# Attention's remaining-stick sums: later key blocks summed on GpSimd, split into high and low parts, and fed to fewer matmuls

A Trainium2 kernel in raw Bass, reviewed for correctness before it was run.

## The reference

~~~python
import jax, jax.numpy as jnp
from jax import lax
import numpy as np
D_MODEL = 1024
BATCH = 1
SEQ = 512
DEPTH = 2
ATT_HEAD_DIM = 64
ATT_DIM = D_MODEL // 2
ATT_HEADS = ATT_DIM // ATT_HEAD_DIM
Q_BLOCK = 128
CONV_DIM = D_MODEL // 2
CONV_WIDTH = 3
POOL_WINDOWS = (2, 4, 8, 16)
N_POOL_GROUPS = len(POOL_WINDOWS)
POOL_DIM = D_MODEL // 2
POOL_GROUP_DIM = POOL_DIM // N_POOL_GROUPS
N_BRANCHES = 3
BRANCH_DIM = D_MODEL // 2
IN_COLS = 3 * ATT_DIM + 3 * CONV_DIM + POOL_DIM + N_BRANCHES * D_MODEL
PEER_HEADS = 8
N_KEYS = 128
N_EXPERTS = N_KEYS * N_KEYS
PEER_QUERY_DIM = 256
PEER_HALF_DIM = PEER_QUERY_DIM // 2
PEER_TOPK = 16
PEER_TOKEN_CHUNK = 128
PLE_DIM = 256
RMS_EPS = 1e-6
kernel_name = "hybrid_stickbreak_conv_pool_peer"
def rmsnorm(x, g):
    xf = x.astype(jnp.float32)
    y = xf * lax.rsqrt(jnp.mean(xf * xf, axis=-1, keepdims=True) + RMS_EPS)
    return (y * g.astype(jnp.float32)).astype(x.dtype)
def stick_breaking_attention(q, k, v):
    b, h, s, dh = q.shape
    nb = s // Q_BLOCK
    scale = dh ** -0.5
    q_blocks = q.reshape(b, h, nb, Q_BLOCK, dh).transpose(2, 0, 1, 3, 4)
    k_pos = jnp.arange(s)
    def block(args):
        blk, q_blk = args
        q_pos = blk * Q_BLOCK + jnp.arange(Q_BLOCK)
        mask = k_pos[None, :] < q_pos[:, None]
        z = jnp.einsum('bhqd,bhkd->bhqk', q_blk, k).astype(jnp.float32) * scale
        log_beta = jax.nn.log_sigmoid(z)
        log_stay = jnp.where(mask, jax.nn.log_sigmoid(-z), 0.0)
        log_remain = lax.cumsum(log_stay, axis=3, reverse=True) - log_stay
        w = jnp.where(mask, jnp.exp(log_beta + log_remain), 0.0)
        return jnp.einsum('bhqk,bhkd->bhqd', w.astype(v.dtype), v)
    out = lax.map(block, (jnp.arange(nb), q_blocks))
    return out.transpose(1, 2, 0, 3, 4).reshape(b, h, s, dh)
def causal_short_conv(u, w):
    s = u.shape[1]
    up = jnp.pad(u, ((0, 0), (CONV_WIDTH - 1, 0), (0, 0)))
    return sum(w[j] * up[:, j:j + s] for j in range(CONV_WIDTH))
def causal_pool_mixer(u, pool_w):
    s = u.shape[1]
    pos = jnp.arange(s)
    outs = []
    for gi, win in enumerate(POOL_WINDOWS):
        ug = u[..., gi * POOL_GROUP_DIM:(gi + 1) * POOL_GROUP_DIM].astype(jnp.float32)
        cs = jnp.cumsum(ug, axis=1)
        shifted = jnp.pad(cs, ((0, 0), (win, 0), (0, 0)))[:, :s]
        count = jnp.minimum(pos + 1, win).astype(jnp.float32)
        pooled = (cs - shifted) / count[None, :, None] - ug
        outs.append(jnp.einsum('bsc,cd->bsd', pooled.astype(u.dtype), pool_w[gi]))
    return jnp.concatenate(outs, axis=-1)
def peer_ffn(xn, w_query, sub_keys, expert_u, expert_v):
    b, s, d = xn.shape
    q = jnp.einsum('bsd,dn->bsn', xn, w_query).reshape(b, s, PEER_HEADS, 2, PEER_HALF_DIM)
    scores = jnp.einsum('bshpc,hpkc->bshpk', q, sub_keys).astype(jnp.float32)
    half_vals, half_idx = lax.top_k(scores, PEER_TOPK)
    cand_vals = (half_vals[..., 0, :, None] + half_vals[..., 1, None, :]).reshape(
        b, s, PEER_HEADS, PEER_TOPK * PEER_TOPK)
    cand_idx = (half_idx[..., 0, :, None] * N_KEYS + half_idx[..., 1, None, :]).reshape(
        b, s, PEER_HEADS, PEER_TOPK * PEER_TOPK)
    top_vals, top_pos = lax.top_k(cand_vals, PEER_TOPK)
    expert_idx = jnp.take_along_axis(cand_idx, top_pos, axis=-1)
    gates = jax.nn.softmax(top_vals, axis=-1)
    n_chunks = (b * s) // PEER_TOKEN_CHUNK
    n_sel = PEER_HEADS * PEER_TOPK
    xc = xn.reshape(n_chunks, PEER_TOKEN_CHUNK, d)
    ic = expert_idx.reshape(n_chunks, PEER_TOKEN_CHUNK, n_sel)
    gc = gates.reshape(n_chunks, PEER_TOKEN_CHUNK, n_sel).astype(xn.dtype)
    def chunk(args):
        x_t, i_t, g_t = args
        u = jnp.take(expert_u, i_t, axis=0)
        act = jax.nn.gelu(jnp.einsum('ted,td->te', u, x_t)) * g_t
        return jnp.einsum('te,ted->td', act, jnp.take(expert_v, i_t, axis=0))
    return lax.map(chunk, (xc, ic, gc)).reshape(b, s, d)
def setup_inputs(seed: int = 0) -> dict:
    key = jax.random.key(seed)
    ks = jax.random.split(key, 20)
    def nrm(k, shape, scale):
        return jax.random.normal(k, shape, jnp.float32) * scale
    return {
        "x": nrm(ks[0], (BATCH, SEQ, D_MODEL), 1.0),
        "p": nrm(ks[1], (DEPTH, BATCH, SEQ, PLE_DIM), 1.0),
        "norm_mix": 1.0 + nrm(ks[2], (DEPTH, D_MODEL), 0.02),
        "w_in": nrm(ks[3], (DEPTH, D_MODEL, IN_COLS), D_MODEL ** -0.5),
        "q_norm": 1.0 + nrm(ks[4], (DEPTH, ATT_HEAD_DIM), 0.02),
        "k_norm": 1.0 + nrm(ks[5], (DEPTH, ATT_HEAD_DIM), 0.02),
        "conv_w": nrm(ks[6], (DEPTH, CONV_WIDTH, CONV_DIM), CONV_WIDTH ** -0.5),
        "pool_w": nrm(ks[7], (DEPTH, N_POOL_GROUPS, POOL_GROUP_DIM, POOL_GROUP_DIM), POOL_GROUP_DIM ** -0.5),
        "pool_scale": 1.0 + nrm(ks[8], (DEPTH, POOL_DIM), 0.02),
        "w_branch": nrm(ks[9], (DEPTH, N_BRANCHES, BRANCH_DIM, D_MODEL), BRANCH_DIM ** -0.5),
        "w_out": nrm(ks[10], (DEPTH, D_MODEL, D_MODEL), D_MODEL ** -0.5),
        "norm_ffn": 1.0 + nrm(ks[11], (DEPTH, D_MODEL), 0.02),
        "w_query": nrm(ks[12], (DEPTH, D_MODEL, PEER_HEADS * PEER_QUERY_DIM), D_MODEL ** -0.5),
        "sub_keys": nrm(ks[13], (DEPTH, PEER_HEADS, 2, N_KEYS, PEER_HALF_DIM), PEER_HALF_DIM ** -0.5),
        "expert_u": nrm(ks[14], (DEPTH, N_EXPERTS, D_MODEL), D_MODEL ** -0.5),
        "expert_v": nrm(ks[15], (DEPTH, N_EXPERTS, D_MODEL), PEER_HEADS ** -0.5),
        "norm_ple": 1.0 + nrm(ks[16], (DEPTH, D_MODEL), 0.02),
        "w_ple_gate": nrm(ks[17], (DEPTH, D_MODEL, D_MODEL), D_MODEL ** -0.5),
        "w_ple_proj": nrm(ks[18], (DEPTH, PLE_DIM, D_MODEL), PLE_DIM ** -0.5),
    }
def reference(x, p, norm_mix, w_in, q_norm, k_norm, conv_w, pool_w, pool_scale, w_branch,
              w_out, norm_ffn, w_query, sub_keys, expert_u, expert_v, norm_ple,
              w_ple_gate, w_ple_proj):
    b, s, _ = x.shape
    splits = np.cumsum([ATT_DIM, ATT_DIM, ATT_DIM, CONV_DIM, CONV_DIM, CONV_DIM, POOL_DIM])
    h = x
    for i in range(DEPTH):
        xn = rmsnorm(h, norm_mix[i])
        proj = jnp.einsum('bsd,dn->bsn', xn, w_in[i])
        q, k, v, cb, cc, cu, pu, gate_logits = jnp.split(proj, splits, axis=-1)
        def heads(t):
            return t.reshape(b, s, ATT_HEADS, ATT_HEAD_DIM).transpose(0, 2, 1, 3)
        qh = rmsnorm(heads(q), q_norm[i])
        kh = rmsnorm(heads(k), k_norm[i])
        att = stick_breaking_attention(qh, kh, heads(v))
        att = att.transpose(0, 2, 1, 3).reshape(b, s, ATT_DIM)
        conv = cb * causal_short_conv(cc * cu, conv_w[i])
        pool = causal_pool_mixer(pu, pool_w[i]) * pool_scale[i]
        branches = jnp.stack([att, conv, pool], axis=2)
        branch_d = jnp.einsum('bsjc,jcd->bsjd', branches, w_branch[i])
        gates = jax.nn.sigmoid(gate_logits.reshape(b, s, N_BRANCHES, D_MODEL))
        mixed = jnp.sum(gates * branch_d, axis=2)
        h = h + jnp.einsum('bsd,de->bse', mixed, w_out[i])
        h = h + peer_ffn(rmsnorm(h, norm_ffn[i]), w_query[i], sub_keys[i], expert_u[i], expert_v[i])
        ple_gate = jax.nn.sigmoid(jnp.einsum('bsd,de->bse', rmsnorm(h, norm_ple[i]), w_ple_gate[i]))
        h = h + ple_gate * jnp.einsum('bsr,rd->bsd', p[i], w_ple_proj[i])
    return h
_drawn_inputs = setup_inputs
def setup_inputs(seed=0):
    import zlib
    import numpy as np
    out = dict(_drawn_inputs(seed))
    spreads = {}
    factors = {'q_norm': 4.365, 'k_norm': 4.07, 'pool_scale': 2.696, 'norm_ple': 32.829}
    for name, (base, spread) in spreads.items():
        noise = np.random.default_rng([zlib.crc32(name.encode()), seed]).standard_normal(out[name].shape)
        drawn = base * np.exp(spread * noise) if base else spread * noise
        out[name] = __import__('jax').numpy.asarray(drawn.astype(out[name].dtype))
    for name, factor in factors.items():
        out[name] = (out[name] * factor).astype(out[name].dtype)
    return out
~~~

## The kernel before

This version passed the check below.

Parts that the change does not touch are left out, as marked.

~~~python
import concourse.bass as bass
from concourse import mybir
from contextlib import ExitStack, contextmanager
P = 128
D, SEQ, DEPTH = 1024, 512, 2
DC = D // P
DH, SCALE_ROOT = 64, 8.0
NBLK = SEQ // P
PAIRS = 4
GROUPS = 4
NB = 3
HP, NK, TOPK = 16, 128, 16
PH = HP // 2
SLOTS = PH * TOPK
EPS = 1e-6
RING, RAW, AHEAD = 8, 4, 4
EG = 4
NG = NK // EG
MT = 3
M = MT * P
N_MIX = 0
N_GATE = N_MIX + 8 * PAIRS
N_BR = N_GATE + NB * DC
N_OUT = N_BR + NB * DC // 2
N_QRY = N_OUT + DC
N_U = N_QRY + HP
N_V = N_U + NK
N_PT = N_V + NK
N_PLE = N_PT + 4
T = N_PLE + DC
assert T % RING == 0 and N_U % RING == 4 and N_V % RING == 4
EARLY = 15
LAST_E = 2 * (EARLY - 1)
X_ODD = N_U + EARLY * EG
X_END = X_ODD + 12 * (EARLY - 1)
assert X_END + 7 * EG == N_PT and NG == 2 * EARLY + 2
TURNS = ((12, 8), (12, 19), (9, 29))
HOT_E, POOL_E, LOOP_E, LAST_T = 36, 100, 100, 116
V_MIX = 0
V_BR = V_MIX + 8 * PAIRS
V_OUT = V_BR + NB * DC
V_QRY = V_OUT + DC
V_PA = V_QRY + HP
V_ADD = V_PA + DC // 2
V_PB = V_ADD + DC
V_ALL = V_PB + DC // 2
A_U = NB * DC
A_PLE = A_U + NK
A_ALL = A_PLE + DC
assert V_ALL % 4 == 0
C_GAIN = 0
C_QG = C_GAIN + DEPTH * 3 * DC
C_KG = C_QG + DEPTH
C_CW = C_KG + DEPTH
C_PS = C_CW + DEPTH * GROUPS * 3
C_WIN = C_PS + DEPTH * GROUPS
C_CNT = C_WIN + GROUPS
C_EPS = C_CNT + GROUPS * 16
C_QEPS = C_EPS + 1
NVEC = C_QEPS + 1
TB = 32
NTB = M // TB
QUADS = M // 4
HOT_END = HOT_E + 4 * NTB
HALF_Q = QUADS // 2
assert TB // 4 == DC and HOT_E + 2 * NTB == EARLY * EG and HOT_END < LOOP_E
DVE_LAYER, DVE_PAIR, DVE_TURN = 197, 11, 2
LOWEST = -3.0e38
class Steps:
    def __init__(self, eng, sem, passed):
        self.eng, self.sem, self.base, self.k, self.passed = eng, sem, 0, 0, passed
    def link(self, ins, apart=False):
        self.k += 1
        ins.then_inc(self.sem, 1)
# ... lines 75 to 85 left out
def trunk_kernel(nc, xT, stream, keys, vec, out):
    f32, f32r, u32 = mybir.dt.float32, mybir.dt.float32r, mybir.dt.uint32
    ALU, ACT, AX = mybir.AluOpType, mybir.ActivationFunctionType, mybir.AxisListType
    gate_table = nc.dram_tensor("gate_table", (NTB, P, NK * TB), f32, kind="Internal").ap()
    early = nc.dram_tensor("early", (P, NK, SEQ), f32, kind="Internal").ap()
# ... lines 91 to 98 left out
    KB = 1024
# ... lines 100 to 107 left out
    negones = sb("negones", o_c + 2048, [P, P])
    tri_r = sb("tri_r", o_c + 1536, [P, P], f32r)
    ones_r = sb("ones_r", o_c + 2048, [P, P], f32r)
    iota = sb("iota", o_c + 2560, [P, NK])
    vt = sb("vt", o_c + 3072, [P, NVEC])
    tailcol = sb("tailcol", o_c + 3712, [P, 1])
    tile0 = sb("tile0", o_c + 3744, [P, 1])
    raw = [sb(f"raw{i}", o_raw + 4 * KB * i, [P, 1024]) for i in range(RAW)]
    hi = [sb(f"hi{i}", o_ring + 8 * KB * i, [P, 1024], f32r) for i in range(RING)]
    lo = [sb(f"lo{i}", o_ring + 8 * KB * i + 4 * KB, [P, 1024], f32r) for i in range(RING)]
    xh = sb("xh", o_x, [P, DC, SEQ], f32r)
    xl = sb("xl", o_x + 16 * KB, [P, DC, SEQ], f32r)
    brh = sb("brh", o_x, [P, 2, GROUPS, SEQ], f32r)
    brl = sb("brl", o_x + 16 * KB, [P, 2, GROUPS, SEQ], f32r)
    sq = sb("sq", o_t + 39 * KB, [P, 2, SEQ])
    sqs = sb("sqs", o_t + 36 * KB, [P, SEQ])
    xt = sb("xt", o_t + 4 * KB, [P, 2, SEQ])
    rs = sb("rs", o_t + 8 * KB, [P, SEQ])
    attE = sb("attE", o_r, [P, NBLK, SEQ])
    attS = sb("attS", o_r + 8 * KB, [P, NBLK, SEQ])
    attW = sb("attW", o_r, [P, NBLK, SEQ])
    attSh = sb("attSh", o_r + 16 * KB, [P, NBLK, SEQ], f32r)
    attSl = sb("attSl", o_r + 8 * KB, [P, NBLK, SEQ], f32r)
    qb = sb("qb", o_r + 24 * KB, [P, SEQ])
    kb = sb("kb", o_r + 26 * KB, [P, SEQ])
    vb = sb("vb", o_r + 28 * KB, [P, NBLK, P])
    vT = sb("vT", o_r + 30 * KB, [P, SEQ])
    qrs = sb("qrs", o_t, [P, SEQ])
    ksq = sb("ksq", o_t + 2 * KB, [P, SEQ])
    ccb = sb("ccb", o_t + 4 * KB, [P, SEQ])
    uc = sb("uc", o_t + 6 * KB, [P, 2 + SEQ])
    pw = sb("pw", o_t + 8256, [P, 5, 16 + SEQ])
    pfirst = sb("pfirst", o_t + 8256 + 10560, [P, 16])
    pv = sb("pv", o_t, [P, SEQ])
    ph = sb("ph", o_r + 30 * KB, [P, SEQ], f32r)
    pl = sb("pl", o_t + 2 * KB, [P, SEQ], f32r)
    BR = sb("BR", o_b, [P, NB, GROUPS, SEQ])
    G3 = sb("G3", o_r, [P, NB, DC, SEQ])
    mh = sb("mh", o_r + 16 * KB, [P, DC, SEQ], f32r)
    ml = sb("ml", o_r + 32 * KB, [P, DC, SEQ], f32r)
    keyh = sb("keyh", o_r, [P, HP, NK], f32r)
# ... lines 149 to 152 left out
    SC = sb("SC", o_t, [P, NBLK, HP, NK])
# ... lines 154 to 170 left out
    LB = sb("LB", o_r + 24 * KB, [P, 2, 4, NK])
    RB = sb("RB", o_r + 28 * KB, [P, 2, 4, NK])
# ... lines 173 to 192 left out
    with ctx:
        bank = [ctx.enter_context(nc.psum_tensor(f"bank{i}", [P, SEQ], f32)) for i in range(8)]
        def sem(name):
            return ctx.enter_context(nc.semaphore(name))
# ... lines 197 to 200 left out
        tile_done = sem("tile_done")
        half_out = sem("half_out")
        vout_ready, turned_back = sem("vout_ready"), sem("turned_back")
        tail_ready, axpy_done = sem("tail_ready"), sem("axpy_done")
        h_in, vrow_in = [sem("h_in0"), sem("h_in1")], [sem(f"vrow_in{i}") for i in range(4)]
        v_out = sem("v_out")
        dve_evac = sem("dve_evac")
        act_evac = sem("act_evac")
        const_ready = sem("const_ready")
        passed = sem("passed")
        sq_ready, sq_used, root_ready = sem("sq_ready"), sem("sq_used"), sem("root_ready")
        xt_ready, xh_ready, xl_ready = sem("xt_ready"), sem("xh_ready"), sem("xl_ready")
        ple_added = sem("ple_added")
        qk_sq, qk_ssq, qk_root = sem("qk_sq"), sem("qk_ssq"), sem("qk_root")
        v_turned, v_ready = sem("v_turned"), sem("v_ready")
        z_ready, abs_ready, ln_ready, sp_ready = sem("z_ready"), sem("abs_ready"), sem("ln_ready"), sem("sp_ready")
        sp_masked, arg_ready, w_ready, w_masked = sem("sp_masked"), sem("arg_ready"), sem("w_ready"), sem("w_masked")
        sp_hi, sp_lo, signs_ready = sem("sp_hi"), sem("sp_lo"), sem("signs_ready")
        pv_ready, pv_taken = sem("pv_ready"), sem("pv_taken")
        pooled, pooled_hi, pooled_lo = sem("pooled"), sem("pooled_hi"), sem("pooled_lo")
        br_hi, br_lo, mix_ready, mix_hi, mix_lo = sem("br_hi"), sem("br_lo"), sem("mix_ready"), sem("mix_hi"), sem("mix_lo")
        keys_hi, keys_lo, qh_ready, scores_out, sc_ready = sem("keys_hi"), sem("keys_lo"), sem("qh_ready"), sem("scores_out"), sem("sc_ready")
        top_ready, ex_ready, slots_ready, turned, tabs_ready = sem("top_ready"), sem("ex_ready"), sem("slots_ready"), sem("turned"), sem("tabs_ready")
        hot_ready = sem("hot_ready")
        hot_used = sem("hot_used")
        staged = sem("staged")
        table_out = [sem("table_out0"), sem("table_out1")]
        gate_in = [sem("gate_in0"), sem("gate_in1")]
        early_in, early_out = [sem("early_in0"), sem("early_in1")], [sem("early_out0"), sem("early_out1")]
        a_ready, ah_ready, al_ready = sem("a_ready"), sem("ah_ready"), sem("al_ready")
        exp_ready, dve_step, pool_step = sem("exp_ready"), sem("dve_step"), sem("pool_step")
        block = ctx.enter_context(nc.Block())
        def apart(eng):
            eng.sem_inc(passed, 1)
        def number(l, k, i=0):
            return l * T + i * 8 + k, l * (T // RAW) + i * 2 + k // RAW
        def width(k):
            k = k % T
            return P if k < N_GATE and k % 8 == 7 else SEQ if k in (N_PT, N_PT + 1) else 1024
        @block.sync
        def _(sp):
# ... lines 242 to 265 left out
        def _(pool):
# ... lines 267 to 270 left out
            steps.link(pool.iota(iota[:, :], [[1, NK]], base=0, channel_multiplier=0,
                                 allow_small_or_imprecise_dtypes=True))
            steps.link(pool.iota(tailcol[:, :], [[1, 1]], base=M, channel_multiplier=1,
                                 allow_small_or_imprecise_dtypes=True))
            for r in (0, DH):
                steps.link(pool.memset(headones[r:r + DH, r:r + DH], 1.0))
            steps.link(pool.affine_select(out=ident[:, :], in_=ones[:, :], compare_op=ALU.is_equal, fill=0.0,
                                          base=0, pattern=[[-1, P]], channel_multiplier=1))
            pool.affine_select(out=negtri[:, :], in_=negones[:, :], compare_op=ALU.is_ge, fill=0.0,
                               base=0, pattern=[[-1, P]], channel_multiplier=1).then_inc(const_ready, 1)
            def keep_later(buf, sb_, done):
                d = buf[:, sb_, sb_ * P:(sb_ + 1) * P]
                pool.affine_select(out=d, in_=d, compare_op=ALU.is_gt, fill=0.0,
                                   base=0, pattern=[[1, P]], channel_multiplier=-1).then_inc(done, 1)
            with pool.Fori(0, DEPTH) as l:
                with pool.Fori(0, 2 * PAIRS) as h:
                    a = l * (8 * PAIRS) + h * 4
                    for i, s in enumerate(reversed(range(NBLK))):
                        pool.wait_ge(sp_ready, a + i + 1)
                        apart(pool)
                        keep_later(attS, s, sp_masked)
                    for i, s in enumerate(reversed(range(NBLK))):
                        pool.wait_ge(w_ready, a + i + 1)
                        apart(pool)
                        keep_later(attW, s, w_masked)
                def gather_squares(o):
                    pool.wait_ge(sq_ready, o * DC + 2)
                    pool.tensor_tensor(sqs[:, :], sq[:, 0, :], sq[:, 1, :], ALU.add).then_inc(sq_used, 2)
                    for c in range(2, DC - 1):
                        pool.wait_ge(sq_ready, o * DC + c + 1)
                        pool.wait_ge(sq_used, 2 + o * DC + c)
                        pool.tensor_tensor(sqs[:, :], sqs[:, :], sq[:, c % 2, :], ALU.add).then_inc(sq_used, 1)
                gather_squares(l * 3 + 1)
                def split(k, i=0):
                    n = l * T + i * 8 + k
                    pool.wait_ge(hi_split, n + 1)
                    pool.tensor_tensor(lo[k % RING][:, :], raw[k % RAW][:, :], hi[k % RING][:, :].bitcast(f32),
                                       ALU.subtract).then_inc(lo_split, 1)
                pool.wait_ge(lo_split, RAW + l * T + N_U + AHEAD)
                apart(pool)
# ... lines 311 to 335 left out
        def _(act):
# ... lines 337 to 344 left out
            def split(l, k, i=0):
# ... lines 346 to 348 left out
                act.wait_ge(tile_done, n + 1)
                act.activation(hi[k % RING][:, 0:w], raw[k % RAW][:, 0:w], ACT.Copy).then_inc(hi_split, 1)
            def square(l, k, c):
                if k == 0:
# ... lines 353 to 359 left out
            def norm(l, k):
# ... lines 361 to 364 left out
                for c in range(DC):
                    act.wait_ge(xt_ready, o * DC + c + 1)
                    act.activation(xh[:, c, :], xt[:, c % 2, :], ACT.Copy).then_inc(xh_ready, 1)
            for z in range(2):
                act.wait_ge(x_in[z], 16)
# ... lines 370 to 373 left out
            act.wait_ge(const_ready, 1)
            act.activation(tri_r[:, :], negtri[:, :], ACT.Copy).then_inc(signs_ready, 1)
            act.activation(ones_r[:, :], negones[:, :], ACT.Copy).then_inc(signs_ready, 1)
            act.wait_ge(vec_in, 16)
            with act.Fori(0, DEPTH) as l:
                norm(l, 0)
                with act.Fori(0, PAIRS) as b:
                    n0 = l * T + b * 8 + RING
                    s2 = l * (2 * PAIRS) + b * 2
                    act.wait_ge(tile_done, n0 + 1)
                    act.activation(ksq[:, :], bank[0][:, :], ACT.Square).then_inc(qk_sq, 1)
                    split(l, 4, b)
                    act.wait_ge(qk_ssq, s2 + 1)
                    act.activation(qrs[:, :], bank[2][:, :], ACT.Sqrt, bias=vt[:, C_QEPS:C_QEPS + 1])\
                       .then_inc(qk_root, 1)
                    act.wait_ge(tile_done, n0 + 2)
                    act.activation(ksq[:, :], bank[1][:, :], ACT.Square).then_inc(qk_sq, 1)
                    split(l, 5, b)
                    act.wait_ge(qk_ssq, s2 + 2)
                    act.activation(ksq[:, :], bank[3][:, :], ACT.Sqrt, scale=1.0 / DH, bias=vt[:, C_EPS:C_EPS + 1])\
                       .then_inc(qk_root, 1)
                    act.preload_act_table_set("natural_log_exp_and_others")
                    split(l, 6, b)
                    for h in range(2):
                        a = (s2 + h) * 4
                        for i, s in enumerate(reversed(range(NBLK))):
                            act.wait_ge(abs_ready, a + i + 1)
                            act.activation(attE[:, s, s * P:SEQ], attE[:, s, s * P:SEQ], ACT.Exp, scale=-1.0)\
                               .then_inc(exp_ready, 1)
                        for i, s in enumerate(reversed(range(NBLK))):
                            act.wait_ge(exp_ready, a + i + 1)
                            act.activation(attE[:, s, s * P:SEQ], attE[:, s, s * P:SEQ], ACT.Ln, bias=1.0)\
                               .then_inc(ln_ready, 1)
                        for i, s in enumerate(reversed(range(NBLK))):
                            act.wait_ge(sp_masked, a + i + 1)
                            act.activation(attSh[:, s, s * P:SEQ], attS[:, s, s * P:SEQ], ACT.Copy).then_inc(sp_hi, 1)
                        split(l, 7 if h == 0 else 9, b)
                        if h:
                            act.wait_ge(pooled, l * PAIRS + b + 1)
                            act.activation(ph[:, :], pv[:, :], ACT.Copy).then_inc(pooled_hi, 1)
                        for i, s in enumerate(reversed(range(NBLK))):
                            act.wait_ge(arg_ready, a + i + 1)
                            act.activation(attW[:, s, s * P:SEQ], bank[4 + s][:, s * P:SEQ], ACT.Exp)\
                               .then_inc(w_ready, 1)
                        split(l, 8 if h == 0 else 10, b)
                    split(l, 11, b)
                act.wait_ge(dve_evac, 4 + l * V_ALL + V_BR)
                apart(act)
                with act.Fori(0, NB) as j:
                    for m in range(DC):
                        act.wait_ge(tile_done, RING + l * T + N_GATE + j * 8 + m + 1)
                        act.activation(G3[:, bass.ds(j, 1), m, :].rearrange("p a t -> p (a t)"), bank[4 + m % 2][:, :],
                                       ACT.Sigmoid).then_inc(act_evac, 1)
                        split(l, N_GATE + m + AHEAD, j)
                for j in range(NB):
                    if j < 2:
                        act.wait_ge(tile_done, RING + l * T + N_BR)
                    else:
                        act.wait_ge(tile_done, RING + l * T + N_BR + DC // 2)
                    for c in range(GROUPS):
                        act.activation(brh[:, j % 2, c, :], BR[:, j, c, :], ACT.Copy).then_inc(br_hi, 1)
                    if j > 0:
                        for k in range(DC // 2):
                            split(l, N_BR + (j - 1) * (DC // 2) + k + AHEAD)
                for m in range(DC):
                    if m % 2 == 0:
                        split(l, N_BR + DC + m // 2 + AHEAD)
                    act.wait_ge(mix_ready, l * DC + m + 1)
                    act.activation(mh[:, m, :], G3[:, 0, m, :], ACT.Copy).then_inc(mix_hi, 1)
                for m in range(DC):
                    split(l, N_OUT + m + AHEAD)
# ... lines 445 to 449 left out
                act.wait_ge(keys_in, l * 16 + 16)
                act.activation(keyh[:, :, :], keyraw[:, :, :], ACT.Copy).then_inc(keys_hi, 1)
                def take_scores(l, i, k):
                    act.wait_ge(scores_out, l * HP + i * 8 + k + 1)
                    act.activation(SC[:, :, bass.ds(i * 8 + k, 1), :].rearrange("p c a k -> p c (a k)"),
                                   bank[2 + k % 2][:, :].rearrange("p (c k) -> p c k", k=NK), ACT.Copy)\
                       .then_inc(sc_ready, 1)
                with act.Fori(0, HP // 8) as i:
                    for k in range(8):
                        act.wait_ge(tile_done, RING + l * T + N_QRY + i * 8 + k + 1)
                        act.activation(qh[:, k % 2, :], bank[k % 2][:, :], ACT.Copy).then_inc(qh_ready, 1)
                        split(l, N_QRY + k + AHEAD, i)
                        if k:
# ... lines 463 to 479 left out
                def exponents(c):
                    act.wait_ge(top_ready, l * NBLK + c + 1)
                    act.activation(ex[:, :, :], ex[:, :, :], ACT.Exp).then_inc(ex_ready, 1)
                for e in range(HOT_E):
# ... lines 484 to 489 left out
                for part, row in enumerate((even(HOT_E), odd(EARLY * EG))):
                    with act.Fori(0, NTB // 4) as i:
                        for b in range(2):
                            act.wait_ge(table_out[b], l * (NTB * 8) + i * 16 + (part * NTB * 4 + 16))
                            for z in range(4):
                                for q in range(2):
# ... lines 496 to 501 left out
                                dense_gelu(N_U + HOT_E + part * 2 * NTB + e, i * 16 + (row + even(e)), i)
                            act.wait_ge(staged, 2 + l * QUADS + i * 16 + (part * HALF_Q + b * 8 + 8))
                            act.dma_start(gate_table[bass.ds(i * 2 + (part * NTB // 2 + b), 1), :, :]
                                          .rearrange("a p n -> (a p) n"),
# ... lines 506 to 518 left out
                def high(g, u):
                    act.wait_ge(a_ready, l * NG + g + 1)
                    act.activation(ah[:, u, :, :], af[:, :, :], ACT.Copy).then_inc(ah_ready, 1)
                for e in range(LAST_T, NK):
                    dense_gelu(N_U + e, e)
# ... lines 524 to 533 left out
                apart(act)
                def period(i, z, prep=True, ahead=True):
                    k0 = N_V + z * EG + AHEAD
                    split(l, k0, i)
# ... lines 538 to 569 left out
        def _(dve):
# ... lines 571 to 577 left out
            def split(l, k, i=0):
# ... lines 579 to 581 left out
                dve.tensor_tensor(lo[k % RING][:, 0:w], raw[k % RAW][:, 0:w],
                                  hi[k % RING][:, 0:w].bitcast(f32), ALU.subtract).then_inc(lo_split, 1)
            def inverse(l, k):
                dve.wait_ge(root_ready, l * 3 + k + 1)
# ... lines 586 to 610 left out
            with steps.loop(DEPTH, DVE_LAYER) as l:
                inverse(l, 0)
                norm(l, 0)
                dve.memset(uc[:, 0:2], 0.0)
                link(dve.memset(pw[:, :, 0:16], 0.0), True)
                with steps.loop(PAIRS, DVE_PAIR) as b:
                    n0 = l * T + b * 8 + RING
                    s1 = l * PAIRS + b
                    split(l, 4, b)
                    def taken(n):
                        dve.wait_ge(dve_evac, 4 + l * V_ALL + b * 8 + n)
                    dve.wait_ge(qk_root, s1 * 2 + 1)
                    link(dve.reciprocal(qrs[:, :], qrs[:, :]))
                    dve.scalar_tensor_tensor(qb[:, :], bank[0][:, :], vt[:, bass.ds(l + C_QG, 1)], qrs[:, :],
# ... lines 625 to 627 left out
                    dve.tensor_copy(vT[:, :], bank[4][:, :]).then_inc(dve_evac, 1)
                    dve.wait_ge(qk_root, s1 * 2 + 2)
                    link(dve.reciprocal(ksq[:, :], ksq[:, :]))
                    dve.scalar_tensor_tensor(kb[:, :], bank[1][:, :], vt[:, bass.ds(l + C_KG, 1)], ksq[:, :],
                                             ALU.mult, ALU.mult).then_inc(dve_evac, 1)
                    def softplus(h, meanwhile):
                        a = s1 * 8 + h * 4
                        for i, s in enumerate(reversed(range(NBLK))):
                            dve.wait_ge(z_ready, a + i + 1)
                            dve.tensor_scalar(attE[:, s, s * P:SEQ].bitcast(u32), bank[4 + s][:, s * P:SEQ].bitcast(u32),
                                              0x7FFFFFFF, None, ALU.bitwise_and).then_inc(abs_ready, 1)
                        if meanwhile is not None:
                            meanwhile()
                        for i, s in enumerate(reversed(range(NBLK))):
                            dve.wait_ge(ln_ready, a + i + 1)
                            dve.scalar_tensor_tensor(attS[:, s, s * P:SEQ], bank[4 + s][:, s * P:SEQ], 0.0,
                                                     attE[:, s, s * P:SEQ], ALU.max, ALU.add).then_inc(sp_ready, 1)
                        for i, s in enumerate(reversed(range(NBLK))):
                            dve.wait_ge(sp_hi, a + i + 1)
                            dve.tensor_tensor(attSl[:, s, s * P:SEQ], attS[:, s, s * P:SEQ],
                                              attSh[:, s, s * P:SEQ].bitcast(f32), ALU.subtract).then_inc(sp_lo, 1)
                    def turn_v():
                        dve.wait_ge(v_turned, s1 + 1)
                        dve.tensor_copy(vb[:, :, :].rearrange("p s c -> p (s c)"), bank[2][:, :]).then_inc(v_ready, 1)
                        split(l, 6, b)
                    def pool_tokens():
                        taken(4)
                        for w in range(GROUPS):
                            link(dve.tensor_tensor(pw[:, w + 1, 16:], pw[:, w, 16:], pw[:, w, 16 - (1 << w):16 + SEQ - (1 << w)],
                                                   ALU.add))
                        total = pw[:, bass.ds(b + 1, 1), :].rearrange("p a t -> p (a t)")
                        link(dve.scalar_tensor_tensor(pv[:, :], total[:, 16:], vt[:, bass.ds(b + C_WIN, 1)], pw[:, 0, 16:],
                                                      ALU.mult, ALU.subtract))
                        link(dve.tensor_tensor(pfirst[:, :], total[:, 16:32], vt[:, bass.ds(b * 16 + C_CNT, 16)], ALU.mult))
                        dve.tensor_tensor(pv[:, 0:16], pfirst[:, :], pw[:, 0, 16:32], ALU.subtract).then_inc(pooled, 1)
                    softplus(0, turn_v)
                    dve.wait_ge(tile_done, n0 + 4)
                    dve.tensor_copy(pw[:, 0, 16:], bank[0][:, :]).then_inc(dve_evac, 1)
                    split(l, 7, b)
                    dve.wait_ge(tile_done, n0 + 5)
# ... lines 668 to 671 left out
                    split(l, 9, b)
                    dve.wait_ge(pooled_hi, s1 + 1)
                    dve.tensor_tensor(pl[:, :], pv[:, :], ph[:, :].bitcast(f32), ALU.subtract).then_inc(pooled_lo, 1)
                    taken(5)
                    dve.wait_ge(tile_done, n0 + 6)
# ... lines 677 to 682 left out
                    for j in (1, 2):
                        link(dve.scalar_tensor_tensor(y, uc[:, j:j + SEQ], tap(j), y, ALU.mult, ALU.add))
                    split(l, 10, b)
                    dve.wait_ge(tile_done, n0 + 7)
                    dve.tensor_tensor(y, bank[1][:, :], y, ALU.mult).then_inc(dve_evac, 1)
                    dve.wait_ge(pv_ready, s1 + 1)
                    dve.tensor_copy(BR[:, 0, bass.ds(b, 1), :].rearrange("p a t -> p (a t)"), bank[3][:, :])\
                       .then_inc(pv_taken, 1)
# ... lines 691 to 703 left out
                def mixed_low(m):
                    dve.wait_ge(mix_hi, l * DC + m + 1)
                    dve.tensor_tensor(ml[:, m, :], G3[:, 0, m, :], mh[:, m, :].bitcast(f32), ALU.subtract).then_inc(mix_lo, 1)
                branch_low(0)
                for j in range(NB):
                    for m in range(DC):
# ... lines 710 to 721 left out
                        if j:
# ... lines 723 to 726 left out
                            else:
                                add.then_inc(mix_ready, 1)
                                if m:
                                    mixed_low(m - 1)
                mixed_low(DC - 1)
                for m in range(DC):
                    dve.wait_ge(tile_done, RING + l * T + N_OUT + m + 1)
                    dve.tensor_tensor(hT[:, m, :], hT[:, m, :], bank[m % 2][:, :], ALU.add).then_inc(dve_evac, 1)
                    split(l, N_OUT + m + AHEAD)
                inverse(l, 1)
                norm(l, 1)
                dve.wait_ge(keys_hi, l + 1)
                dve.tensor_tensor(keyl[:, :, :], keyraw[:, :, :], keyh[:, :, :].bitcast(f32), ALU.subtract).then_inc(keys_lo, 1)
                with dve.Fori(0, HP // 8) as i:
                    for k in range(8):
# ... lines 742 to 749 left out
                def select(c):
# ... lines 751 to 780 left out
                    for z, eq in ((0, eqi), (1, eqj)):
# ... lines 782 to 785 left out
                        link(dve.tensor_reduce(slot3[:, z, :, :], eq[:, :, :, :], AX.X, ALU.add))
                    dve.wait_ge(ex_ready, l * NBLK + c + 1)
                    link(dve.tensor_reduce(ssum[:, 0, :], ex[:, :, :], AX.X, ALU.add))
                    link(dve.reciprocal(ssum[:, 1, :], ssum[:, 0, :]))
# ... lines 790 to 838 left out
                def low(g, u):
                    dve.wait_ge(ah_ready, l * NG + g + 1)
                    dve.tensor_tensor(al[:, u, :, :], af[:, :, :], ah[:, u, :, :].bitcast(f32), ALU.subtract)\
                       .then_inc(al_ready, 1)
                def period(i, z, prep=True):
                    k0 = N_V + z * EG + AHEAD
                    if prep:
# ... lines 846 to 850 left out
                    for r in range(4):
                        dve.wait_ge(vrow_in[r], l * (SLOTS * 4) + i * 32 + (z * 16 + 16))
                        dve.wait_ge(axpy_done, l * SLOTS + i * 8 + (z * 4 + r + 1))
                        dve.scalar_tensor_tensor(acc[:, :], vrow[r][:, :], aval[:, z, r:r + 1], acc[:, :],
                                                 ALU.mult, ALU.add).then_inc(axpy_done, 1)
                        split(l, k0 + r, i)
                        if prep and r == 1:
# ... lines 858 to 877 left out
                def project(m):
                    if m < DC - 1:
                        dve.wait_ge(v_out, l * (DC - 1) + m + 1)
                    else:
                        dve.wait_ge(tile_done, RING + l * T + N_PLE)
                    dve.tensor_copy(pj[:, m, :], bank[(6 if m < DC // 2 else 4) + m % 2][:, :]).then_inc(dve_evac, 1)
                for m in range(DC // 2):
                    project(m)
                    split(l, N_PT + m + AHEAD)
                for c in range(DC):
                    dve.wait_ge(turned_back, l * DC + c + 1)
                    dve.tensor_tensor(hT[:, c, :], hT[:, c, :], bank[c % 4][:, :], ALU.add).then_inc(dve_evac, 1)
                project(DC // 2)
                inverse(l, 2)
# ... lines 892 to 894 left out
                for m in range(DC):
                    dve.wait_ge(act_evac, 2 + l * A_ALL + A_PLE + m + 1)
                    link(dve.tensor_tensor(pj[:, m, :], pj[:, m, :], ge[:, m % 2, :], ALU.mult))
                    dve.tensor_tensor(hT[:, m, :], hT[:, m, :], pj[:, m, :], ALU.add).then_inc(ple_added, 1)
                    split(l, N_PLE + m + AHEAD)
        @block.tensor
        def _(pe):
# ... lines 902 to 910 left out
            def dense(l, k, out_ap, mov, i=0, after=None, half=None):
                if half != 1:
                    pe.wait_ge(lo_split, RAW + l * T + i * 8 + k + 1)
                for c in range(DC) if half is None else range(half * DC // 2, (half + 1) * DC // 2):
                    if after is not None:
                        pe.wait_ge(after[0], after[1] + c + 1)
# ... lines 917 to 919 left out
            def norm_sum(l, k, c):
                pe.wait_ge(sq_ready, (l * 3 + k) * DC + c + 1)
                pe.matmul(bank[6][:, :], ones[:, :], sq[:, c % 2, :], start=c == 0, stop=c == DC - 1,
                          skip_group_check=True).then_inc(sq_used, 1)
            def last_sums(o):
                pe.wait_ge(sq_used, 2 + o * DC + DC - 1)
                pe.matmul(bank[6][:, :], ones[:, :], sqs[:, :], start=True, stop=False, skip_group_check=True)
                pe.wait_ge(sq_ready, o * DC + DC)
                pe.matmul(bank[6][:, :], ones[:, :], sq[:, 1, :], start=False, stop=True,
                          skip_group_check=True).then_inc(sq_used, 1)
            for c in range(DC):
                norm_sum(0, 0, c)
            pe.wait_ge(signs_ready, 2)
            with pe.Fori(0, DEPTH) as l:
                with pe.Fori(0, PAIRS) as b:
                    s1 = l * PAIRS + b
                    v0 = l * V_ALL + b * 8
                    def taken(n):
                        pe.wait_ge(dve_evac, v0 + 4 + n)
                    def mix(k, to, half=None):
                        dense(l, k, bank[to][:, :], (xh, xl), b, (xl_ready, l * 3 * DC) if k == 0 else None, half)
                    def ssq(z):
                        pe.wait_ge(qk_sq, s1 * 2 + z + 1)
                        pe.matmul(bank[2 + z][:, :], headones[:, :], ksq[:, :], start=True, stop=True).then_inc(qk_ssq, 1)
                    def scores(h):
                        r = h * DH
                        for s in reversed(range(NBLK)):
                            pe.matmul(bank[4 + s][:, s * P:SEQ], kb[r:r + DH, s * P:(s + 1) * P], qb[r:r + DH, s * P:SEQ],
                                      start=True, stop=True, skip_group_check=True).then_inc(z_ready, 1)
                    def remain(h):
                        a = s1 * 8 + h * 4
                        for i, s in enumerate(reversed(range(NBLK))):
                            pe.wait_ge(sp_lo, a + i + 1)
                            for j in range(s, NBLK):
                                for part in (attSh, attSl):
                                    ins = pe.matmul(bank[4 + s][:, j * P:SEQ], (tri_r if j == s else ones_r)[:, :],
                                                    part[:, j, j * P:SEQ], start=False, stop=True, skip_group_check=True)
                            ins.then_inc(arg_ready, 1)
                    def weigh(h):
                        r = h * DH
                        pe.wait_ge(w_masked, s1 * 8 + h * 4 + 4)
                        for s in range(NBLK):
                            ins = pe.matmul(bank[3][r:r + DH, s * P:SEQ], vb[:, s, r:r + DH], attW[:, s, s * P:SEQ],
                                            start=s == 0, stop=s == NBLK - 1, skip_group_check=True)
                        return ins
                    taken(-1)
                    mix(0, 0)
                    taken(0)
                    mix(1, 1)
                    ssq(0)
                    mix(2, 4, 0)
                    pe.wait_ge(pv_taken, s1 + 1)
                    ssq(1)
                    mix(2, 4, 1)
                    taken(1)
                    mix(3, 0)
                    taken(3)
                    scores(0)
                    for s in range(NBLK):
                        ins = pe.transpose(bank[2][:, s * P:(s + 1) * P], vT[:, s * P:(s + 1) * P], ident[:, :])
                    ins.then_inc(v_turned, 1)
# ... lines 981 to 983 left out
                    mix(5, 0, 0)
                    pe.wait_ge(v_ready, s1 + 1)
                    weigh(0)
                    scores(1)
# ... lines 988 to 991 left out
                    mix(6, 1, 1)
                    pe.wait_ge(pooled_lo, s1 + 1)
                    pe.wait_ge(lo_split, RAW + l * T + b * 8 + 8)
                    three(bank[2][:, :], (7, 0), ph[:, :], pl[:, :], True, True).then_inc(tile_done, 1)
                    weigh(1).then_inc(pv_ready, 1)
                with pe.Fori(0, NB) as j:
# ... lines 998 to 1000 left out
                for j in range(NB):
                    for m in range(DC):
# ... lines 1003 to 1006 left out
                        for c in range(GROUPS):
                            if m == 0:
                                pe.wait_ge(br_lo, (l * NB + j) * GROUPS + c + 1)
                            ins = three(bank[m % 2][:, :], (k % RING, (m % 2 * GROUPS + c) * P), brh[:, j % 2, c, :],
                                        brl[:, j % 2, c, :], c == 0, c == GROUPS - 1)
                        ins.then_inc(tile_done if m % 2 else half_out, 1)
                for m in range(DC):
                    pe.wait_ge(dve_evac, 4 + l * V_ALL + V_OUT + m - 1)
# ... lines 1015 to 1074 left out
                experts(LAST_T, NK - LAST_T)
                def values(i, z, first=False, last=False):
                    pe.wait_ge(al_ready, l * NG + i * 2 + z + 1)
                    for k in range(EG):
# ... lines 1079 to 1155 left out
def kernel(**inputs):
# ... lines 1157 to 1178 left out
    aps = [nc.dram_tensor(f"in_{k}", v.shape, mybir.dt.from_np(v.dtype), kind="ExternalInput").ap() for k, v in ins.items()]
    out = nc.dram_tensor("out_0", (P, DC, SEQ), mybir.dt.float32, kind="ExternalOutput").ap()
# ... lines 1181 to 1185 left out
~~~

## The change

In `remain(h)` each key block adds the negated sums of all later blocks with one pair of all-ones matmuls per later block. The change lets GpSimd add up the later blocks of `attS` once per head, into `laterS[1]` (blocks 2 and 3) and `laterS[0]` (blocks 1 to 3). ScalarE and VectorE split these sums into f32r high and low parts, and TensorE needs only one pair of all-ones matmuls for blocks 0 and 1. The new buffers sit in the unused lower triangles of `attE`/`attW` and `attSh`, so no SBUF is added.

~~~diff
--- before.py
+++ after.py
@@ -126,8 +126,11 @@
     attE = sb("attE", o_r, [P, NBLK, SEQ])
     attS = sb("attS", o_r + 8 * KB, [P, NBLK, SEQ])
     attW = sb("attW", o_r, [P, NBLK, SEQ])
     attSh = sb("attSh", o_r + 16 * KB, [P, NBLK, SEQ], f32r)
+    laterS = [sb("laterS0", o_r + 6 * KB, [P, 384]), sb("laterS1", o_r + 4 * KB, [P, 256])]
+    laterH = [sb("laterH0", o_r + 22 * KB, [P, 384], f32r), sb("laterH1", o_r + 20 * KB, [P, 256], f32r)]
+    laterL = [sb("laterL0", o_r + 6 * KB, [P, 384], f32r), sb("laterL1", o_r + 4 * KB, [P, 256], f32r)]
     attSl = sb("attSl", o_r + 8 * KB, [P, NBLK, SEQ], f32r)
     qb = sb("qb", o_r + 24 * KB, [P, SEQ])
     kb = sb("kb", o_r + 26 * KB, [P, SEQ])
     vb = sb("vb", o_r + 28 * KB, [P, NBLK, P])
@@ -215,8 +218,9 @@
         v_turned, v_ready = sem("v_turned"), sem("v_ready")
         z_ready, abs_ready, ln_ready, sp_ready = sem("z_ready"), sem("abs_ready"), sem("ln_ready"), sem("sp_ready")
         sp_masked, arg_ready, w_ready, w_masked = sem("sp_masked"), sem("arg_ready"), sem("w_ready"), sem("w_masked")
         sp_hi, sp_lo, signs_ready = sem("sp_hi"), sem("sp_lo"), sem("signs_ready")
+        later_ready, later_hi, later_lo = sem("later_ready"), sem("later_hi"), sem("later_lo")
         pv_ready, pv_taken = sem("pv_ready"), sem("pv_taken")
         pooled, pooled_hi, pooled_lo = sem("pooled"), sem("pooled_hi"), sem("pooled_lo")
         br_hi, br_lo, mix_ready, mix_hi, mix_lo = sem("br_hi"), sem("br_lo"), sem("mix_ready"), sem("mix_hi"), sem("mix_lo")
         keys_hi, keys_lo, qh_ready, scores_out, sc_ready = sem("keys_hi"), sem("keys_lo"), sem("qh_ready"), sem("scores_out"), sem("sc_ready")
@@ -288,8 +292,17 @@
                     for i, s in enumerate(reversed(range(NBLK))):
                         pool.wait_ge(sp_ready, a + i + 1)
                         apart(pool)
                         keep_later(attS, s, sp_masked)
+                    r = l * (4 * PAIRS) + h * 2
+                    pool.wait_ge(sp_masked, a + 3)
+                    pool.tensor_copy(laterS[1][:, 0:P], attS[:, 2, 2 * P:3 * P])
+                    pool.tensor_tensor(laterS[1][:, P:2 * P], attS[:, 2, 3 * P:SEQ], attS[:, 3, 3 * P:SEQ], ALU.add)\
+                        .then_inc(later_ready, 1)
+                    pool.tensor_copy(laterS[0][:, 0:P], attS[:, 1, P:2 * P])
+                    pool.wait_ge(later_ready, r + 1)
+                    pool.tensor_tensor(laterS[0][:, P:3 * P], attS[:, 1, 2 * P:SEQ], laterS[1][:, :], ALU.add)\
+                        .then_inc(later_ready, 1)
                     for i, s in enumerate(reversed(range(NBLK))):
                         pool.wait_ge(w_ready, a + i + 1)
                         apart(pool)
                         keep_later(attW, s, w_masked)
@@ -406,8 +419,11 @@
                                .then_inc(ln_ready, 1)
                         for i, s in enumerate(reversed(range(NBLK))):
                             act.wait_ge(sp_masked, a + i + 1)
                             act.activation(attSh[:, s, s * P:SEQ], attS[:, s, s * P:SEQ], ACT.Copy).then_inc(sp_hi, 1)
+                        for i in range(2):
+                            act.wait_ge(later_ready, (s2 + h) * 2 + i + 1)
+                            act.activation(laterH[1 - i][:, :], laterS[1 - i][:, :], ACT.Copy).then_inc(later_hi, 1)
                         split(l, 7 if h == 0 else 9, b)
                         if h:
                             act.wait_ge(pooled, l * PAIRS + b + 1)
                             act.activation(ph[:, :], pv[:, :], ACT.Copy).then_inc(pooled_hi, 1)
@@ -645,8 +661,12 @@
                         for i, s in enumerate(reversed(range(NBLK))):
                             dve.wait_ge(sp_hi, a + i + 1)
                             dve.tensor_tensor(attSl[:, s, s * P:SEQ], attS[:, s, s * P:SEQ],
                                               attSh[:, s, s * P:SEQ].bitcast(f32), ALU.subtract).then_inc(sp_lo, 1)
+                        for i in range(2):
+                            dve.wait_ge(later_hi, s1 * 4 + h * 2 + i + 1)
+                            dve.tensor_tensor(laterL[1 - i][:, :], laterS[1 - i][:, :], laterH[1 - i][:, :].bitcast(f32),
+                                              ALU.subtract).then_inc(later_lo, 1)
                     def turn_v():
                         dve.wait_ge(v_turned, s1 + 1)
                         dve.tensor_copy(vb[:, :, :].rearrange("p s c -> p (s c)"), bank[2][:, :]).then_inc(v_ready, 1)
                         split(l, 6, b)
@@ -949,12 +969,20 @@
                     def remain(h):
                         a = s1 * 8 + h * 4
                         for i, s in enumerate(reversed(range(NBLK))):
                             pe.wait_ge(sp_lo, a + i + 1)
-                            for j in range(s, NBLK):
+                            for part in (attSh, attSl):
+                                ins = pe.matmul(bank[4 + s][:, s * P:SEQ], tri_r[:, :], part[:, s, s * P:SEQ],
+                                                start=False, stop=True, skip_group_check=True)
+                            if s == 2:
                                 for part in (attSh, attSl):
-                                    ins = pe.matmul(bank[4 + s][:, j * P:SEQ], (tri_r if j == s else ones_r)[:, :],
-                                                    part[:, j, j * P:SEQ], start=False, stop=True, skip_group_check=True)
+                                    ins = pe.matmul(bank[4 + s][:, 3 * P:SEQ], ones_r[:, :], part[:, 3, 3 * P:SEQ],
+                                                    start=False, stop=True, skip_group_check=True)
+                            if s < 2:
+                                pe.wait_ge(later_lo, s1 * 4 + h * 2 + 2 - s)
+                                for part in (laterH, laterL):
+                                    ins = pe.matmul(bank[4 + s][:, (s + 1) * P:SEQ], ones_r[:, :], part[s][:, :],
+                                                    start=False, stop=True, skip_group_check=True)
                             ins.then_inc(arg_ready, 1)
                     def weigh(h):
                         r = h * DH
                         pe.wait_ge(w_masked, s1 * 8 + h * 4 + 4)
~~~

## The check

The check is the build for the chip, then a run in the instruction-level simulator with its race detector on. The run must end, and the outputs must be finite and agree with the reference within bounds. The ways it can end:

A. it passes
B. a data race: two accesses to the same memory (SBUF, PSUM or DRAM) that nothing orders, a PSUM bank conflict among them
C. a semaphore race: a wait that different increments can meet, or an increment or clear that is not ordered with a wait and can change what the wait sees
D. deadlock or hang: instructions wait on each other for ever, whether the build finds the cycle, the simulator stops, or the run times out
E. NaN or inf turns up in an output or on the way
F. wrong values: finite, but they differ from the reference by more than the check allows
G. a read of memory that was never written or still holds another tile's data, or an access out of bounds
H. the build refuses the kernel: no space, an operand or instruction that the hardware rules do not allow, or a check of the builder such as low-precision accumulation
I. the chip stops the program with an error

## The review, before the run

**Placement.** Each block is 2 KB per partition, and block s uses columns `s * P:SEQ` only.
- Block 3 leaves 384 columns (1536 bytes) free and block 2 leaves 256 (1024 bytes).
- `laterS0` at 6 KB and `laterS1` at 4 KB fit exactly into those gaps of `attE`/`attW`. `laterH` fits the same gaps of `attSh` at 22 and 20 KB.
- Every visible access to `attE`, `attW` and `attSh` uses `s * P:SEQ` or the diagonal block, so nothing else touches the gaps within a head.

**Algebra.** `laterS[1]` is block 2 at queries 256:384, and blocks 2+3 at 384:512. `laterS[0]` is block 1 at 128:256, then block 1 plus `laterS[1]` at 256:512. These equal the old sums over `j > s`. Block 2 keeps its single later block. The extra fp32 rounding is harmless.

**Counts.** Each new semaphore rises by 2 per head and 16 per layer.
- Pool's `r = l * (4 * PAIRS) + h * 2` matches.
- ACT's `(s2 + h) * 2 + i + 1` and DVE's `s1 * 4 + h * 2 + i + 1` match.
- PE's `2 - s` gives 1 for block 1 and 2 for block 0, in the order produced.
- Each semaphore has one incrementing engine, so no semaphore race is visible.

**Reuse across heads.** PE raises `arg_ready` after its `laterL` matmuls, ACT waits on it before raising `w_ready`, and Pool waits for all four `w_ready` before the next head. `laterS`, `laterH` and `laterL` are therefore free when the next head rewrites them. G3 comes after the same chain.

**Pool's own order.** `laterS[1]` is read back only after `pool.wait_ge(later_ready, r + 1)`. The `tensor_copy` without an increment is covered by the following Pool instruction's increment, if the detector takes completion on one engine as ordered.

**Deadlock.** The chain Pool → ACT → DVE → PE → ACT → Pool advances forward. No new wait needs a later result.

**Least trusted: the source `attS` itself.** `attSl` is declared at `o_r + 8 * KB`, the same address as `attS`. VectorE's low-part step therefore overwrites `attS` in place: `dve.tensor_tensor(attSl[:, s, s * P:SEQ], attS[:, s, s * P:SEQ], ...)`. It waits only for `sp_hi, a + i + 1`.

ACT raises that after `sp_masked, a + i + 1` and its copy into `attSh`. Before the change Pool's last touch of a block was the mask that raised `sp_masked`, so this was enough.

Now Pool reads the blocks again after masking. Tracing the first head, with a = 0:
1. Pool masks block 3 and `sp_masked` becomes 1.
2. ACT copies `attSh[:, 3]` and `sp_hi` becomes 1.
3. DVE may now write `attSl[:, 3, 384:512]` over `attS[:, 3, 384:512]`.
4. Pool has yet to mask blocks 2, 1 and 0, and only then reads `attS[:, 3, 3 * P:SEQ]` for `laterS[1]`.

Blocks 2 and 1 have the same exposure through `sp_hi` 2 and 3. Nothing makes DVE wait for `later_ready`: its first wait tied to Pool's sums is `later_hi`, which follows the whole `attSl` loop. Pool's wait on `sp_masked, a + 3` orders Pool only after its own masks.

The Pool reads and DVE writes of the same bytes are therefore unordered, from the first head on. If DVE wins, `laterS` receives the small low residue in place of the softplus value and the weights come out wrong. The race detector should report the pair whichever side wins.

**Other checks.** The f32r operands are written as f32r by ACT and DVE, as before. Pool touches only SBUF. Matmul widths are at most 512. Nothing unwritten is read.

Chances: A 3%, B 90%, C 1%, D 1%, E 0.5%, F 3%, G 0.5%, H 0.5%, I 0.5%.

Forecast: B.

## The result

The version read memory that it had not written, or went out of bounds.

~~~text
RuntimeError: Attempt to read data for sbuf tensor attS_90 (id: 47) accessed memory that's potentially conflicting with
  - attSl_99 (line 98, 
~~~

## The repair

A later version passed the same check. Against the failing version:

~~~diff
--- before.py
+++ after.py
@@ -289,18 +289,19 @@
             with pool.Fori(0, DEPTH) as l:
                 with pool.Fori(0, 2 * PAIRS) as h:
                     a = l * (8 * PAIRS) + h * 4
                     for i, s in enumerate(reversed(range(NBLK))):
                         pool.wait_ge(sp_ready, a + i + 1)
                         apart(pool)
                         keep_later(attS, s, sp_masked)
                     r = l * (4 * PAIRS) + h * 2
                     pool.wait_ge(sp_masked, a + 3)
+                    apart(pool)
                     pool.tensor_copy(laterS[1][:, 0:P], attS[:, 2, 2 * P:3 * P])
                     pool.tensor_tensor(laterS[1][:, P:2 * P], attS[:, 2, 3 * P:SEQ], attS[:, 3, 3 * P:SEQ], ALU.add)\
                         .then_inc(later_ready, 1)
                     pool.tensor_copy(laterS[0][:, 0:P], attS[:, 1, P:2 * P])
                     pool.wait_ge(later_ready, r + 1)
                     pool.tensor_tensor(laterS[0][:, P:3 * P], attS[:, 1, 2 * P:SEQ], laterS[1][:, :], ALU.add)\
                         .then_inc(later_ready, 1)
                     for i, s in enumerate(reversed(range(NBLK))):
                         pool.wait_ge(w_ready, a + i + 1)
@@ -654,18 +655,20 @@
                                               0x7FFFFFFF, None, ALU.bitwise_and).then_inc(abs_ready, 1)
                         if meanwhile is not None:
                             meanwhile()
                         for i, s in enumerate(reversed(range(NBLK))):
                             dve.wait_ge(ln_ready, a + i + 1)
                             dve.scalar_tensor_tensor(attS[:, s, s * P:SEQ], bank[4 + s][:, s * P:SEQ], 0.0,
                                                      attE[:, s, s * P:SEQ], ALU.max, ALU.add).then_inc(sp_ready, 1)
                         for i, s in enumerate(reversed(range(NBLK))):
                             dve.wait_ge(sp_hi, a + i + 1)
+                            if s:
+                                dve.wait_ge(later_ready, s1 * 4 + h * 2 + (2 if s == 1 else 1))
                             dve.tensor_tensor(attSl[:, s, s * P:SEQ], attS[:, s, s * P:SEQ],
                                               attSh[:, s, s * P:SEQ].bitcast(f32), ALU.subtract).then_inc(sp_lo, 1)
                         for i in range(2):
                             dve.wait_ge(later_hi, s1 * 4 + h * 2 + i + 1)
                             dve.tensor_tensor(laterL[1 - i][:, :], laterS[1 - i][:, :], laterH[1 - i][:, :].bitcast(f32),
                                               ALU.subtract).then_inc(later_lo, 1)
                     def turn_v():
                         dve.wait_ge(v_turned, s1 + 1)
                         dve.tensor_copy(vb[:, :, :].rearrange("p s c -> p (s c)"), bank[2][:, :]).then_inc(v_ready, 1)
~~~

## Which parts matter

Each of these was run through the same check:

- only the part of the repair at lines 298 to 298 (from `pool.tensor_copy(laterS[1][:, 0:P], attS[:, 2, 2 * P:3 * P])`) of the failing version: read memory that it had not written, or went out of bounds, as before
- only the part of the repair at lines 663 to 663 (from `dve.tensor_tensor(attSl[:, s, s * P:SEQ], attS[:, s, s * P:SEQ],`) of the failing version: passed the check

## Why

**The fault.** Two names cover the same bytes. `attS = sb("attS", o_r + 8 * KB, ...)` and `attSl = sb("attSl", o_r + 8 * KB, ...)` start at one address, so VectorE's low-part step overwrites the softplus values where they lie:

`dve.tensor_tensor(attSl[:, s, s * P:SEQ], attS[:, s, s * P:SEQ], ...)`

Before the change this was safe. VectorE waits on `sp_hi, a + i + 1`. ScalarE raises that only after waiting on `sp_masked, a + i + 1` and copying the block into `attSh`. GpSimd's mask was the last GpSimd access to the block, so `sp_hi` covered every earlier user.

The change gives GpSimd a second use of blocks 3, 2 and 1, after all the masks have been issued. Nothing makes VectorE wait for these reads. Take the first head, where `a = 0`:

1. GpSimd masks block 3, and `sp_masked` reaches 1.
2. ScalarE copies block 3 into `attSh`, and `sp_hi` reaches 1.
3. VectorE is now free to write `attSl[:, 3, 384:512]`. After `sp_hi` 2 and 3 it is free to write blocks 2 and 1.
4. GpSimd may still have to mask blocks 2, 1 and 0. Only then does it read `attS[:, 2, 2 * P:3 * P]`, then columns 384:512 of blocks 2 and 3, then block 1.

The first VectorE wait that depends on GpSimd's sums is `later_hi`, which comes after the whole `attSl` loop. The new wait `pool.wait_ge(sp_masked, a + 3)` looks only backwards, at GpSimd's own masks.

A read through `attS` therefore meets bytes that `attSl` may have overwritten. That is what the tool reports: a read of `attS_90` that is potentially conflicting with `attSl_99`. The missing order is an ordinary write-after-read hazard. It was probably reported as a bad read because the reader and the writer use different tensor names; the message names both.

**The repair.** The line that cures it is the wait before the subtraction:

`dve.wait_ge(later_ready, s1 * 4 + h * 2 + (2 if s == 1 else 1))`, under `if s:`.

The base `s1 * 4 + h * 2` equals GpSimd's `r`. In the first head, blocks 3 and 2 wait for 1 and block 1 waits for 2.

- The first increment follows the sums' one read of block 3 and their two reads of block 2.
- The second follows the sums' two reads of block 1.
- Block 0 needs no wait, because no sum reads it.

The plain `tensor_copy` calls carry no increment, but each is followed by a GpSimd instruction that does. The wait closes no cycle, since `later_ready` depends on masks and not on low parts. It restores the missing order, so it is a cure and not a way of quieting the checker.

The runs of parts decide this. The VectorE wait alone passed. The added `apart(pool)` alone failed as before. `apart` only does `eng.sem_inc(passed, 1)`, and no wait shown on VectorE looks at `passed`.

**Not settled.** The message is cut off, so it does not show which engine's read of `attS` was caught, which instruction made it, or in which head. The cost of the wait in time was not run.

## On a chip

Yes, it could do harm: if VectorE's write lands first, GpSimd sums the small low residue in place of the softplus value, and the attention weights go wrong without an error, depending on timing. This rests on the code's shared address and missing wait, and on the Trainium skill's "Trainium Architecture — The Big Picture", which calls unsynchronised access to the same memory by independent engines a real hazard; no chip run is shown.

## The review in hindsight

The review found the cause and chose another letter: it forecast B at 90% and gave G 0.5%, while the tool reported the hazard as a bad read.

The deciding step was noticing that `attSl` "is declared at `o_r + 8 * KB`, the same address as `attS`", then asking whether `sp_hi` still covered the last GpSimd access. Its trace of the first head, and its remark that `later_hi` comes only after the whole `attSl` loop, match the repair that passed alone.

The slip was in turning cause into outcome. It wrote "The race detector should report the pair whichever side wins" and closed G with "Nothing unwritten is read". The second line considered only unwritten bytes. Case G also includes reading bytes that hold another tile's data, and the overwrite goes through a second tensor name, so a read through `attS` could fall there. The shared address of the two tensors, which the review had already named, was enough to give G a real share.

## What to carry to other kernels

When a change adds a reader to a buffer, look for every other tensor declared at the same address, and check that each in-place overwriter waits for the new reader and not only for the old last one. A wait on the reader's side for its own inputs does not hold back a later writer on another engine. When the overwrite goes through a different tensor name, this missing order may be reported as a bad read of memory rather than as a race. Check that the writer waits for the new reader's completion; in the runs above, adding that wait alone passed the check.
